# A change to a kernel

A Trainium2 kernel in raw Bass. Each change is traced through the code before it is run; then its result is given, and at the end why.

## The inputs

From the reference program:

~~~python
D_MODEL = 1024
BATCH = 1
SEQ = 1024
DEPTH = 2
DEC_BATCH = 8
DEC_SEQ = 1
PAST_LEN = 512
PAGE_SIZE = 128
N_A_LAYERS = DEPTH // 2
N_B_LAYERS = DEPTH - N_A_LAYERS
CHUNK = 128
CM_EXPAND = 2
CM_WIDTH = CM_EXPAND * D_MODEL
CM_GROUPS = 8
CM_GROUP_DIM = CM_WIDTH // CM_GROUPS
FA_HEAD_DIM = 64
FA_HEADS = D_MODEL // FA_HEAD_DIM
FA_WIDTH = FA_HEADS * FA_HEAD_DIM
Q_BLOCK = 128
DEEPNORM_ALPHA = (2.0 * DEPTH) ** 0.25
DEEPNORM_BETA = (8.0 * DEPTH) ** -0.25
FORGET_BIAS_INIT = 2.0
LN_EPS = 1e-5
kernel_name = 'hybrid_gmlp_fox_yoco_step'
~~~

The reference program's inputs, by name, type and shape:

~~~text
x_prompt: float32 [1, 1024, 1024]
x_sample: float32 [8, 1, 1024]
c_prompt: float32 [1, 1024]
c_sample: float32 [8, 1024]
cache_k: float32 [40, 128, 16, 64]
cache_v: float32 [40, 128, 16, 64]
cache_logf: float32 [40, 128, 16]
page_table: int32 [8, 4]
w_ada: float32 [2, 1024, 3072]
b_ada: float32 [2, 3072]
ln_g: float32 [2, 1024]
ln_b: float32 [2, 1024]
cm_w_in: float32 [1, 1024, 6144]
cm_b_in: float32 [1, 6144]
cm_ln_v_g: float32 [1, 2048]
cm_ln_v_b: float32 [1, 2048]
cm_w_s: float32 [1, 8, 128, 128]
cm_b_s: float32 [1, 8, 128]
cm_w_out: float32 [1, 2048, 1024]
cm_b_out: float32 [1, 1024]
kv_w: float32 [1024, 2064]
kv_b: float32 [2064]
fa_w_in: float32 [1, 1024, 2048]
fa_b_in: float32 [1, 2048]
fa_w_out: float32 [1, 1024, 1024]
fa_b_out: float32 [1, 1024]
~~~

## The kernel

This version passes the check below. Parts that the changes do not touch are left out, as marked.

~~~python
from contextlib import ExitStack
import concourse.bass as bass
from concourse import mybir
F32 = mybir.dt.float32
F32R = mybir.dt.float32r
BF16 = mybir.dt.bfloat16
I32 = mybir.dt.int32
ACT = mybir.ActivationFunctionType
ALU = mybir.AluOpType
AX = mybir.AxisListType
P = 128
D = 1024
KB = D // P
T = 1024
TT = T // P
NS = 8
# ... lines 17 to 19 left out
WB = W // P
H = 16
HD = 64
NP = 4
PAST = NP * P
HALF = 512
ALPHA = 4.0 ** 0.25
# ... lines 27 to 42 left out
def wait(eng, sem, value):
    if isinstance(value, int) and value <= 0:
        return
    eng.wait_ge(sem, value)
def settle(eng, sem):
    eng.sem_inc(sem, 1)
def trunk(nc, units, w_ada0, w_ada, c_t, x_t, cols_d, ws_t, bs_row, ln_rows, table, cache_k, cache_v, cache_f,
          y_out, ys_out, k_out, v_out, f_out, kqv_s_out, vn_out):
    ctx = ExitStack()
    with ctx:
        sems = {}
        def S(name):
            if name not in sems:
                sems[name] = ctx.enter_context(nc.semaphore(name))
            return sems[name]
# ... lines 58 to 110 left out
        KA = at("KA", [P, 2, T], F32R, R1 + 32768)
        QA = at("QA", [P, 2, T], F32R, R1 + 40960)
# ... lines 113 to 129 left out
        r2T = at("r2T", [P, KB, T], F32, R1)
# ... lines 131 to 133 left out
        g_row = at("g_row", [P, D], F32, R3 + 12288)
        b_row = at("b_row", [P, D], F32, R3 + 36864)
        fg2 = at("fg2", [P, 2, HALF], F32, R3 + 16384)
        PZ = at("PZ", [P, NP, NS, 2 * H], F32, R3 + 40960)
        y2_rest = at("y2_rest", [P, KB, T], F32, R1 + 32768)
        pages_y = at("pages_y", [P, KB // 2, 2, T], F32, R2 + 32768)
# ... lines 140 to 153 left out
        fsw = at("fsw", [P, KB // 2, KB, P], F32, R2 + 16384)
        fs_row = at("fs_row", [P, D], F32, R3 + 24576)
# ... lines 156 to 172 left out
        rS = const("rS", [P, KB, NS])
        x1S = const("x1S", [P, KB, 9])
# ... lines 175 to 185 left out
        gS = const("gS", [P, KB, NS])
        lst = const("lst", [P, 2, 6])
        lmv = const("lmv", [P, 2, 2])
        lr = const("lr", [P, 2])
        lnm = const("lnm", [P, 2])
# ... lines 191 to 204 left out
        oS = at("oS", [P, KB, NS], F32, R3 + 12032)
        ptab = const("ptab", [1, NS * NP], I32)
        def col(name, i=None):
            a, n = COLS[name]
            return cols[:, a:a + n] if i is None else cols[:, a + i:a + i + 1]
        def col_at(name, i):
            a, _ = COLS[name]
            return cols[:, bass.ds(a + i, 1)] if not isinstance(i, int) else col(name, i)
        def wide(ap, n):
            return ap.rearrange("p (a o) -> p a o", o=1).broadcast_to([ap.shape[0], ap.shape[1], n])
# ... lines 215 to 217 left out
        def bank(b):
            return ps[b // 2][:, b % 2, :]
        SUMS = {1: 3, 2: 3, 3: 7}
        def pair(n):
            return ps[n][:, :, :].rearrange("p a b -> p (a b)")
# ... lines 223 to 228 left out
        def value_page(n, g):
            if VALUE_SLOT[n] == 3:
                return pages_y[:, g, :, 0:HALF]
            page = pages_r3[:, g, :] if VALUE_SLOT[n] == 2 else pages[:, VALUE_SLOT[n], g, :]
# ... lines 233 to 242 stand in the diff
                   [(b, 1) for b in range(KB - 1, JOINT + 1, -1)] + [(b, q) for q in (2, 3) for b in (JOINT + 1, JOINT)]
        STEPS = len(FA_ORDER)
        def fa_tokens(m):
            q = FA_ORDER[m][1]
            return slice(q * HALF, (q + 1) * HALF) if m < STEPS - 4 else slice(q * QUARTER, (q + 1) * QUARTER)
        def fa_width(m):
            return HALF if m < STEPS - 4 else QUARTER
# ... lines 250 to 254 left out
        FA_RAW = [(U_FA + i) // 2 + 1 for i in range(KB)]
        for i in range(KB, len(FA_BLOCK)):
# ... lines 257 to 264 stand in the diff
        KIND = (0, 1, 2, 3)
        SCALED = (1, 3)
# ... lines 267 to 273 left out
        def peak_out(qt, h):
            return ps[1 + qt % 2][:, h, 0:(qt + 1) * P] if qt < 4 else pair(2 - h)[:, 0:(qt + 1) * P]
        def columns(t):
            return slice(t * P, (t + 1) * P)
        def fa_bank(m):
            return bank(m if m in (2, 3) else m % 2)[:, 0:fa_width(m)]
        def ln_pair(t, n0):
            if n0 == 0:
                return 2 if t == TT - 2 else 1
            return TILE_PAIR[t]
# ... lines 284 to 291 left out
        FORWARD_AT = {0: 0, 2: 1, 5: 2, 8: 3, 11: 4}
# ... lines 293 to 307 left out
        def _(sp):
# ... lines 309 to 447 left out
            for h in range(2):
                rows = slice(h * NS * NP // 2, (h + 1) * NS * NP // 2)
                sp.dma_start(kp2[:, rows, :], scr_k[rows, :, LATE * P:KB * P].rearrange("n t f -> t n f"))\
# ... lines 451 to 456 left out
            def load_fa(i):
                sp.wait_ge(S("lo_ready"), U_FA + FA_PREV[i] + 1)
# ... lines 459 to 465 stand in the diff
                sp.dma_start(xb2[:, m % 2, 0:fa_width(m)], scr_x[FA_ORDER[m][0], :, fa_tokens(m)]).then_inc(S(f"xb2_in{m % 2}"), 16)
                if m == 1:
# ... lines 468 to 471 left out
                if m == 9:
                    sp.wait_ge(S("pages_used"), SCORED)
                    sp.wait_ge(S("d_tr"), 2)
                    sp.dma_start(g_row[:, :], ln_rows[0:1, :].broadcast_to([P, D])).then_inc(S("rows_in"), 16)
                    sp.dma_start(b_row[:, :], ln_rows[1:2, :].broadcast_to([P, D])).then_inc(S("rows_in"), 16)
                if m == 10:
                    load_fa(KB)
# ... lines 479 to 490 stand in the diff
        @block.gpsimd
        def _(pool):
# ... lines 493 to 512 left out
            def norm_v(j):
                wait(pool, S("spatial_done"), j)
                pool.wait_ge(S("v_norm"), 1)
                g.tensor_tensor(vcur[:, :, :], V[:, j, :, :], wide(vr[:, :], P), ALU.mult).then_inc(S("vcur_step"), 1)
                pool.wait_ge(S("vcur_step"), 2 * j + 1)
                g.tensor_tensor(vcur[:, :, :], vcur[:, :, :], wide(vnm[:, :], P), ALU.add)\
# ... lines 519 to 538 left out
            def x_low(t):
                pool.wait_ge(S("x1_hi"), t + 1)
                g.tensor_tensor(x_lo[:, :, t * P:(t + 1) * P], x1f[:, :, x1_columns(t)],
                                x_hi[:, :, t * P:(t + 1) * P].bitcast(F32), ALU.subtract).then_inc(S("x1_ready"), 1)
# ... lines 543 to 548 left out
            def scale(j, q, k0, k1):
# ... lines 550 to 579 left out
            def p_low(j, c):
                half, kt, off, slot, diag = chunk(c)
                for h in range(2):
# ... lines 583 to 585 left out
                    g.tensor_tensor(p_lo[:, r, off:HALF], parg[:, r, off:HALF], p_hi[:, r, off:HALF].bitcast(F32),
                                    ALU.subtract).then_inc(S("p_ready"), 1)
# ... lines 588 to 633 left out
            for n in range(NS):
                if n < 2:
                    pool.wait_ge(S("pages_used"), SCORED - 4 + 4 * n)
                elif n == 2:
                    pool.wait_ge(S("d_step"), 1)
                elif n < 5:
                    pool.wait_ge(S("pages_used"), SCORED + n - 2)
                elif n == 5:
                    pool.wait_ge(S("fa_mm"), FIRST_HALF)
# ... lines 643 to 646 left out
            for b in range(KB // 2):
                pool.dma_start(fsw[:, b, :, :], units[U_FA - WB + b, :, :, :]).then_inc(S("fsw_in"), 16)
            pool.wait_ge(S("pages_used"), SCORED + 6)
            for b in range(KB // 2):
                pool.dma_start(pages_y[:, b, :, 0:HALF], units[U_FA - WB + KB // 2 + b, :, :, :].rearrange("p (a k) c -> p a (k c)", a=2))\
                    .then_inc(S("fsw_in"), 16)
# ... lines 653 to 655 left out
        def _(act):
            A = nc.scalar.activation
            def hi(u, slot, n, free="hl_used", value=None):
                act.wait_ge(S(f"raw_in{slot}"), 16 * n)
                wait(act, S(free), u - 1 if value is None else value)
                A(w_hi[:, slot, :, :], raw[:, slot, :, :], ACT.Copy).then_inc(S("hi_ready"), 1)
            act.wait_ge(S("c_in"), 32)
            A(thc[:, :, :], cT[:, :, :], ACT.Tanh, scale=0.5).then_inc(S("act_step"), 1)
            def m9_out(n):
                act.wait_ge(S("ada0_mm"), n + 1)
                A(m9[:, n % 2, :], bank(6 + n % 2), ACT.Copy).then_inc(S("m9_ready"), 1)
            for q in range(4):
# ... lines 668 to 670 left out
                for k in (2 * q, 2 * q + 1):
                    act.wait_ge(S("hf_ready"), k + 1)
                    A(h_hi[:, k, 0:T], tmps[k % 2][:, 0:T], ACT.Copy).then_inc(S("h_hi_ready"), 1)
                    if k == 2 * q:
                        act.wait_ge(S("hs_ready"), q + 1)
                        A(h_hi[:, k:k + 2, T:TA], hsf[:, k:k + 2, :], ACT.Copy).then_inc(S("act_step"), 1)
                    if k == 1:
                        hi(1, 1, 1, value=0)
            def gelu_v(j, s):
# ... lines 680 to 682 left out
                for t in range(3):
                    last = A(tmps[s][:, t * TH:(t + 1) * TH], third(s, t), ACT.Gelu_apprx_tanh,
                             bias=col_at("b_in", WB + j))
# ... lines 686 to 700 left out
            def y_high(k):
                act.wait_ge(S("y_ready"), k + 1)
                A(y_hi[:, k, :], yT[:, k, :], ACT.Copy).then_inc(S("y_hi_ready"), 1)
            def act_zu(j):
# ... lines 705 to 707 left out
                for t in range(3):
                    last = A(tmp0[:, t * TH:(t + 1) * TH], third(0, t), ACT.Tanh, bias=hbz[:, bass.ds(j, 1)], scale=0.5)
# ... lines 710 to 716 left out
                for t in range(3):
                    last = A(tmp1[:, t * TH:(t + 1) * TH], third(1, t), ACT.Gelu_apprx_tanh, bias=col_at("b_in", j))
# ... lines 719 to 725 left out
            for k in range(WB):
                if k >= 2:
                    y_high(k)
                if k in SPLIT_AT:
                    u = SPLIT_AT[k]
# ... lines 731 to 750 stand in the diff
                    A(lr[:, t % 2:t % 2 + 1], lr[:, t % 2:t % 2 + 1], ACT.Sqrt).then_inc(S("ln_sqrt"), 1)
            def layer_norm_hat(t, n0, dst, free):
# ... lines 753 to 763 stand in the diff
                    act.wait_ge(S(f"scr_x_out{t % 2}"), 16 * (t // 2))
                    act.wait_ge(S("x1_hi"), t - 1)
                    act.wait_ge(S("x1_ready"), t - 1)
                for k in range(KB // 2, KB):
                    last = A(x1f[:, k, x1_columns(t)], pair(2 + t % 2)[:, k * P:(k + 1) * P], ACT.Identity,
                             bias=col("ln_b", k), scale=col("ln_g", k))
                last.then_inc(S("x1f_upper"), 1)
            def x1_hi(t):
# ... lines 772 to 775 left out
                A(x_hi[:, :, t * P:(t + 1) * P], x1f[:, :, x1_columns(t)], ACT.Copy).then_inc(S("x1_hi"), 1)
            def split_hi(j, q):
                u = U_B + 4 * j + q
                slot = (U_B + q) % 2
                if q in SCALED:
                    act.wait_ge(S("w_scaled"), 2 * j + (q + 1) // 2)
                    settle(act, S("settled"))
                    A(w_hi[:, slot, :, :], w_sc[:, slot, :, :], ACT.Copy).then_inc(S("hi_ready"), 1)
                    return
                n = 2 * j + (U_B + q) // 2 + 1
                free = ("hl_used", u - 1) if isinstance(j, int) and 4 * j + q < 2 else ("mm", 12 * j + 3 * q - 3)
                hi(u, slot, n, *free)
            def hat1_act(t):
                layer_norm_hat(t, 0, xhat[:, :, columns(t % 2)], "ln1_back")
            def norm1_act(t):
                layer_norm_root(t, 0)
# ... lines 792 to 795 left out
            for bb in range(2 * KB):
                for s in range(2):
# ... lines 798 to 801 left out
                    if n - 2 in FORWARD_AT:
                        hat1_act(FORWARD_AT[n - 2])
                    if n - 1 in BACK_AT:
                        back1_act(BACK_AT[n - 1])
                    if n - 1 in FORWARD_AT:
                        layer_norm_root(FORWARD_AT[n - 1], 0)
# ... lines 808 to 822 left out
            def z_tanh(j, half):
# ... lines 824 to 829 left out
                A(zth[:, half, :], bank(half), ACT.Tanh, bias=hbz2[:, 0:1], scale=0.5).then_inc(S("z_th2"), 1)
            def evac(j, q, half):
                kind = KIND[q]
                src = bank(half)
                cs = slice(half * HALF, half * HALF + HALF)
                act.wait_ge(S("mm"), 1 if isinstance(j, int) and 12 * j + 3 * q + half == 0 else 12 * j + 3 * q + half + 2)
                if q == 0:
# ... lines 837 to 843 left out
                    dst, bias = kf, col_at("b_kqvz", j)
                elif q == 2:
# ... lines 846 to 850 left out
                    dst, bias = vT, col_at("b_kqvz", 2 * KB + j)
                else:
                    wait(act, S("kq_lo"), 4 * j)
                    act.wait_ge(S("ev_s"), 4 * j + 2)
                    dst, bias = qf, kqvzS[:, 1, j, 8:9]
                settle(act, S("settled"))
                A(dst[:, cs], src, ACT.Identity, bias=bias).then_inc(S("ev_h"), 1)
            def take_sums(j, half):
# ... lines 859 to 863 left out
                A(rc[0:HD, :], bank(6)[HD:P, :], ACT.Copy).then_inc(S("o_sums"), 1)
                A(rc[HD:P, :], bank(7)[0:HD, :], ACT.Copy).then_inc(S("o_sums"), 1)
            def kq_high(j, n):
                tile, src = ((KA, kf), (QA, qf))[n]
# ... lines 868 to 870 left out
                for h in range(2):
                    rows = slice(h * HD, (h + 1) * HD)
                    A(tile[rows, h, :], src[rows, :], ACT.Copy).then_inc(S("kq_hi"), 1)
            def v_hi(j):
# ... lines 875 to 879 left out
                A(Vst[:, 0, :, 0:3:2, :], pair(3).rearrange("p (t h d) -> p t h d", t=TT, h=2), ACT.Copy).then_inc(S("v_hi"), 1)
            def shift(j, half):
# ... lines 882 to 884 left out
                A(mb[:, :, :], ps[1][:, :, :], ACT.Copy).then_inc(S("mb_ready"), 1)
            def probs(j, c):
                half, kt, off, slot, diag = chunk(c)
                for h in range(2):
# ... lines 889 to 891 left out
                    A(parg[:, r, off:HALF], parg[:, r, off:HALF], ACT.Exp, scale=SCALE).then_inc(S("p_exp"), 1)
                    act.wait_ge(S("p_exp"), 24 * j + 2 * c + h + 1)
                    A(p_hi[:, r, off:HALF], parg[:, r, off:HALF], ACT.Copy).then_inc(S("p_hi"), 1)
# ... lines 895 to 899 left out
            A(fe[:, :], fe[:, :], ACT.Exp, scale=-1.0).then_inc(S("act_step"), 1)
            act.wait_ge(S("act_step"), 6)
            A(fe[:, :], fe[:, :], ACT.Ln, bias=1.0).then_inc(S("act_step"), 1)
# ... lines 903 to 907 left out
            def y2_high(k):
# ... lines 909 to 918 left out
                A(y2_hi[:, (k + 6) % KB, :], y2T[:, k, :], ACT.Copy).then_inc(S("y2_hi"), 1)
            def last_y2_high(half):
                cs = slice(half * HALF, half * HALF + HALF)
                act.wait_ge(S("o_step"), 8 * KB - 4 + 4 * half)
                A(y2_hi[:, KB - 3, cs], y2T[:, KB - 1, cs], ACT.Copy).then_inc(S("y2_hi"), 1)
# ... lines 924 to 974 left out
            def tok(n, dst, src):
                act.wait_ge(S("tok_mm"), n)
                A(dst[:, :], pair(src)[0:NS, :], ACT.Copy).then_inc(S("tok_ready"), 1)
            for m in range(STEPS):
                b = FA_ORDER[m][0]
                act.wait_ge(S("fa_mm"), m + 1)
                wait(act, S("r2_ready"), m - 1)
                A(fg2[:, m % 2, 0:fa_width(m)], fa_bank(m), ACT.Identity, bias=gb[:, b:b + 1], scale=g1[:, b:b + 1])\
# ... lines 983 to 991 left out
                if m == 7:
                    act.wait_ge(S("d_tr"), 2)
                    A(PZ[:, :, :, :].rearrange("p a b c -> p (a b) c"), over(ones[:, 0:2 * H].bitcast(F32), NP * NS), ACT.Copy, scale=0.0)\
                        .then_inc(S("pz_zero"), 1)
                    act.wait_ge(S("d_step"), 1)
# ... lines 997 to 1015 stand in the diff
            v = nc.vector
            chain = [0]
            def link(ins):
                chain[0] += 1
                ins.then_inc(S("dve_chain"), 1)
                dve.wait_ge(S("dve_chain"), chain[0])
            def lo(u, slot):
                dve.wait_ge(S("hi_ready"), u + 1)
                v.tensor_tensor(w_lo[:, slot, :, :], raw[:, slot, :, :], w_hi[:, slot, :, :].bitcast(F32), ALU.subtract)\
                    .then_inc(S("lo_ready"), 1)
            def lo_scaled(u, slot):
                dve.wait_ge(S("hi_ready"), u + 1)
                v.tensor_tensor(w_lo[:, slot, :, :], w_sc[:, slot, :, :], w_hi[:, slot, :, :].bitcast(F32), ALU.subtract)\
                    .then_inc(S("lo_ready"), 1)
            dve.wait_ge(S("c_in"), 32)
            dve.wait_ge(S("act_step"), 1)
# ... lines 1032 to 1040 left out
            def first_modulations(q):
                a = 2 * q
                dve.wait_ge(S("m_fold"), q + 1)
                src = bank(6 + q % 2)[:, 0:4 * 9].rearrange("p (s a n) -> p s a n", s=2, n=9)
                v.tensor_tensor(mT[:, a:a + 2, :], src[:, 0, :, :], wide(cols[:, a:a + 2], 9), ALU.add)
                link(v.tensor_tensor(mT[:, 8 + a:10 + a, :], src[:, 1, :, :], wide(cols[:, 8 + a:10 + a], 9), ALU.add))
                link(v.tensor_scalar(one_p[:, a:a + 2], mT[:, 8 + a:10 + a, 8], 1.0, None, ALU.add))
            def h_samples(q):
# ... lines 1049 to 1053 left out
                dve.wait_ge(S("act_step"), q + 2)
                link(v.tensor_tensor(h_lo[:, a:a + 2, T:TA], hsf[:, a:a + 2, :], h_hi[:, a:a + 2, T:TA].bitcast(F32), ALU.subtract))
            def h_low(k):
                dve.wait_ge(S("h_hi_ready"), k + 1)
                v.tensor_tensor(h_lo[:, k, 0:T], tmps[k % 2][:, 0:T], h_hi[:, k, 0:T].bitcast(F32), ALU.subtract)\
# ... lines 1059 to 1084 left out
            def store_v(j, s):
# ... lines 1086 to 1088 left out
                v.tensor_copy(V[:, j, :, :], pair(3).rearrange("p (t c) -> p t c", c=P)).then_inc(S("v_stored"), 1)
# ... lines 1090 to 1137 left out
            v.tensor_tensor(sgS[:, :, :], sgS[:, :, :], wide(col("b_s0"), NS), ALU.add).then_inc(S("vn_s"), 1)
# ... lines 1139 to 1142 left out
            def y_low(k):
                dve.wait_ge(S("y_hi_ready"), k + 1)
                v.tensor_tensor(y_lo[:, k, :], yT[:, k, :], y_hi[:, k, :].bitcast(F32), ALU.subtract).then_inc(S("y_split"), 1)
                if k in SPLIT_AT:
                    lo(SPLIT_AT[k], SPLIT_AT[k] % 2)
            def dve_zu(j):
# ... lines 1149 to 1160 left out
                v.scalar_tensor_tensor(sgm[:, :, :], pair(3).rearrange("p (t c) -> p t c", c=P), col_at("v_g", j),
# ... lines 1162 to 1184 left out
            def gates(layer, bname):
                a = 24 * layer + 16
                link(v.tensor_scalar(g1[:, :], mT[:, a:a + 8, 8], 1.0, None, ALU.add))
                v.tensor_scalar(gS[:, :, :], mT[:, a:a + 8, 0:NS], 1.0, None, ALU.add)
                link(v.tensor_tensor(gb[:, :], g1[:, :], col(bname), ALU.mult))
            dve.wait_ge(S("ada0_mm"), 5)
            link(modulation(bank(6)[:, 0:18], 14 + 2 * WB))
            gates(0, "b_out")
            v.tensor_scalar(one_p[:, :], mT[:, 32:40, 8], 1.0, None, ALU.add).then_inc(S("gate_ready"), 1)
# ... lines 1194 to 1214 stand in the diff
                dve.wait_ge(S("ln1_back"), t + 1)
                if 2 <= t < TT - 1:
                    dve.wait_ge(S(f"scr_x_out{t % 2}"), 16 * (t // 2))
                    dve.wait_ge(S("x1_hi"), t - 1)
                    dve.wait_ge(S("x1_ready"), t - 1)
                for k in range(KB // 2):
                    last = v.tensor_scalar(x1f[:, k, x1_columns(t)], pair(2 + t % 2)[:, k * P:(k + 1) * P],
                                           col("ln_g", k), col("ln_b", k), ALU.mult, ALU.add)
# ... lines 1223 to 1225 left out
            def decode_in():
                residual_s(xS[:, :, :])
                link(sample_norm(2, rS[:, :, :], KB, "ln_g", 0, "ln_b", x1S[:, :, 0:NS]))
                v.tensor_copy(x1S[:, :, 8], mT[:, 24:32, 8])
                v.tensor_copy(hS[:, :, 8], mT[:, 24:32, 8])
                link(v.tensor_scalar(hS[:, :, 0:NS], mT[:, 32:40, 0:NS], 1.0, None, ALU.add))
                link(v.tensor_tensor(hS[:, :, 0:NS], hS[:, :, 0:NS], x1S[:, :, 0:NS], ALU.mult))
                v.tensor_tensor(hS[:, :, 0:NS], hS[:, :, 0:NS], mT[:, 24:32, 0:NS], ALU.add).then_inc(S("s_in"), 1)
            for bb in range(2 * KB):
                for s in range(2):
                    n = 2 * (bb - KB) + s
                    u = U_OUT + 2 * bb + s + 1
                    if u >= U_BOTH:
                        lo(u, u % 2)
# ... lines 1240 to 1246 stand in the diff
                c0, c1 = (0, TE) if bb < KB else (TE, T)
                if bb >= KB:
                    v.tensor_scalar(rS[:, b, :], bank(bb % 2)[:, T - TE:TA - TE], col("b_out", b), None, ALU.add)
# ... lines 1250 to 1259 stand in the diff
                dve.wait_ge(S("mm"), 2 if first else 12 * j + 3 * q + 1)
                settle(dve, S("settled"))
                v.tensor_copy(samp[:, :], bank(4)[:, 0:P] if first else bank(1)[:, 0:P]).then_inc(S("samp_ready"), 1)
            def evac_s(j, q):
                kind = KIND[q]
                dve.wait_ge(S("samp_fold"), 4 * j + q + 1)
                src = bank(5)[:, 0:9] if isinstance(j, int) and 4 * j + q == 0 else bank(1)[:, P:P + 9]
                v.tensor_scalar(kqvzS[:, kind, j, :], src, col_at("b_kqvz", kind * KB + j), None, ALU.add)\
# ... lines 1268 to 1272 left out
            def z_evac(j, half):
                cs = slice(half * HALF, half * HALF + HALF)
# ... lines 1275 to 1280 left out
            def z_gate(j, half):
                cs = slice(half * HALF, half * HALF + HALF)
# ... lines 1283 to 1285 left out
            def v_lo(j):
                dve.wait_ge(S("v_hi"), j + 1)
                settle(dve, S("settled"))
                v.tensor_tensor(Vst[:, 1, :, 0:3:2, :], pair(3).rearrange("p (t h d) -> p t h d", t=TT, h=2),
                                Vst[:, 0, :, 0:3:2, :].bitcast(F32), ALU.subtract)\
                    .then_inc(S("v_hl"), 1)
            def kq_low(j, n):
                tile, src = ((KA, kf), (QA, qf))[n]
                for h in range(2):
                    rows, other = slice(h * HD, (h + 1) * HD), slice((1 - h) * HD, (2 - h) * HD)
                    dve.wait_ge(S("kq_hi"), 4 * j + 2 * n + h + 1)
                    settle(dve, S("settled"))
                    v.tensor_tensor(tile[other, h, :], src[rows, :], tile[rows, h, :].bitcast(F32), ALU.subtract)\
                        .then_inc(S("kq_lo"), 1)
            def y2_low(k):
                dve.wait_ge(S("y2_hi"), k + 1)
                v.tensor_tensor(y2_lo[:, k, :], y2T[:, k, :], y2_hi[:, (k + 6) % KB, :].bitcast(F32), ALU.subtract)\
                    .then_inc(S("y2_split"), 1)
            def last_y2_low(half):
                cs = slice(half * HALF, half * HALF + HALF)
# ... lines 1306 to 1357 left out
            def peak_round(j, half):
# ... lines 1359 to 1361 left out
                for h in range(2):
                    v.tensor_tensor(md[:, h, :].rearrange("p (t q) -> p t q", t=4), over(ident[:, :], 4),
                                    wide(nmin[:, h, 4 * half:4 * half + 4], P), ALU.mult).then_inc(S("nr_ready"), 1)
            def key_decay(j):
                wait(dve, S("arg_ready"), 24 * j)
                src = ccol[:, 2 * j:2 * j + 2, :] if isinstance(j, int) else ccol[:, bass.ds(2 * j, 2), :]
                v.tensor_copy(cph[:, :, :], src).then_inc(S("cph_in"), 1)
# ... lines 1369 to 1402 left out
            def invert(j, half, part):
# ... lines 1404 to 1407 left out
                v.reciprocal(rc[:, ps_], rc[:, ps_]).then_inc(S("o_step"), 1)
# ... lines 1409 to 1436 left out
            dve.wait_ge(S("act_step"), 7)
            v.scalar_tensor_tensor(fp[:, :], fp[:, :], 0.0, fe[:, :], ALU.min, ALU.subtract).then_inc(S("f_step"), 1)
# ... lines 1439 to 1446 left out
            def phase(j, more, keys):
# ... lines 1448 to 1545 left out
                else:
                    for k in range(2, KB - 1):
                        y2_low(k)
                    gates(1, "fa_b_out")
# ... lines 1550 to 1578 left out
            def logits():
                dve.wait_ge(S("d_tr"), 2)
                v.scalar_tensor_tensor(Ld[:, PAST:PAST + 1], dn[:, 2:3], SCALE, cd[:, PAST:PAST + 1], ALU.mult, ALU.subtract)
                link(v.scalar_tensor_tensor(Ld[:, 0:PAST], bank(5), SCALE, cd[:, 0:PAST], ALU.mult, ALU.subtract))
                v.tensor_reduce(dn[:, 0:1], Ld[:, :], AX.X, ALU.max, negate=True).then_inc(S("d_step"), 1)
            def weights():
                dve.wait_ge(S("d_exp"), 1)
                link(v.reciprocal(dn[:, 1:2], dn[:, 1:2]))
                link(v.tensor_scalar(Ld[:, :], Ld[:, :], dn[:, 1:2], None, ALU.mult))
                v.tensor_scalar(pdx[:, :], maskp[:, :], Ld[:, PAST:PAST + 1], None, ALU.mult).then_inc(S("d_step"), 1)
            def spread_weights():
# ... lines 1590 to 1592 left out
                    v.tensor_copy(PZ[:, :, b, (b % 2) * H:(b % 2 + 1) * H], bank(4).rearrange("p (a b) -> p a b", b=P)[:, :, b * H:(b + 1) * H])
                v.tensor_copy(pd[:, :], bank(5)[0:NS, 0:P]).then_inc(S("d_step"), 1)
            def gate_s():
# ... lines 1596 to 1601 stand in the diff
                                wide(hm[:, :], HD), ALU.mult).then_inc(S("d_step"), 1)
            def gated_s():
                dve.wait_ge(S("d_o"), 1)
                v.scalar_tensor_tensor(oS[:, :, :], bank(7)[:, 0:KB * NS].rearrange("p (a b) -> p a b", b=NS), 0.5,
# ... lines 1606 to 1620 stand in the diff
                v.scalar_tensor_tensor(r2T[:, FA_ORDER[m][0], fa_tokens(m)], xb2[:, m % 2, 0:fa_width(m)],
                                       ALPHA, fg2[:, m % 2, 0:fa_width(m)], ALU.mult, ALU.add).then_inc(S("r2_ready"), 1)
                if m in FA_FREED:
# ... lines 1624 to 1641 left out
                if m == 7:
                    weights()
                if m == 8:
# ... lines 1645 to 1670 stand in the diff
            norm_var(3)
            norm_out(3, KB, "ln_g", KB, "ln_b", rS[:, :, :]).then_inc(S("ys_ready"), 1)
        @block.tensor
        def _(pe):
# ... lines 1675 to 1679 left out
            def first_ada(q):
                pe.wait_ge(S(f"ada_in{q}"), 32)
                cs = slice(q % 2 * 2 * P, (q % 2 + 1) * 2 * P)
                for part in range(2):
                    for k in range(KB):
                        rows = slice(32 * (k % 4), 32 * (k % 4) + 32)
                        last = mm(bank(6 + q % 2)[rows, 2 * P * part:2 * P * (part + 1)], sc_pad[:, k, :], ada_first[:, q // 2 + 2 * part, k, cs],
# ... lines 1687 to 1766 left out
            def modulations(j, a):
                pe.wait_ge(S(f"ada_ring_in{a}"), 16 * j + 16)
                for k in range(KB):
                    rows = slice(32 * (k % 4), 32 * (k % 4) + 32)
                    last = mm(bank(4 + a)[rows, TH:TH + P], sc_pad[:, k, :], ada_ring[:, a, k, :], start=k < 4, stop=k >= 4)
                last.then_inc(S("ada_used"), 1)
            def block_zu(j):
# ... lines 1774 to 1786 left out
                for t in range(TT):
                    rhs = wsT[:, g, :] if g is not None else wsT[:, bass.ds(block_zu.g, 1), :].rearrange("p a c -> p (a c)")
                    last = mm(pair(3)[:, t * P:(t + 1) * P], vcur[:, t, :], rhs, start=True, stop=True)
# ... lines 1790 to 1802 left out
            def ln_forward(t, src, n0):
                if n0 == 0 and t == TT - 2:
# ... lines 1805 to 1811 stand in the diff
                    pe.wait_ge(S("r_ready"), KB if t == 0 else 2 * KB)
                for k in range(KB):
                    last = nc.tensor.transpose(pair(ln_pair(t, n0))[:, k * P:(k + 1) * P], src[:, k, t * P:(t + 1) * P], ident[:, :])
                last.then_inc(S("ln_tr"), 1)
            def ln_backward(t):
                pe.wait_ge(S("ln_hat"), t + 1)
                wait(pe, S("x1f_ready"), t - 1)
                wait(pe, S("x1f_upper"), t - 1)
                for k in range(KB):
                    last = nc.tensor.transpose(pair(2 + t % 2)[:, k * P:(k + 1) * P], xhat[:, k, columns(t % 2)], ident[:, :])
# ... lines 1822 to 1863 left out
            def sample_rows(out, slot, src):
                for k in range(KB):
                    rows = slice(32 * (k % 4), 32 * (k % 4) + 9)
# ... lines 1867 to 1898 left out
            for k in range(KB):
# ... lines 1900 to 1905 left out
                if k == 4:
                    sample_rows(bank(4)[:, 0:P], 1, x1S).then_inc(S("mm"), 1)
# ... lines 1908 to 2121 left out
            def decode_weights():
                pe.wait_ge(S("d_step"), 2)
# ... lines 2124 to 2126 left out
            def decode_values(n):
                if n == 0:
                    pe.wait_ge(S("d_step"), 3)
# ... lines 2130 to 2133 left out
                for h in range(2):
                    for g in range(4):
                        rows = slice(2 * H * g, 2 * H * (g + 1))
# ... lines 2137 to 2142 stand in the diff
                    pe.wait_ge(S("fg2_ready"), m - 1)
                    for k in range({2: KB - 1, 3: KB // 2}.get(m, 0), KB):
                        last = fa_step(m, k)
# ... lines 2146 to 2152 left out
                    mm(bank(6)[0:NS, 0:H], fS[:, :], ident[0:H, 0:H], start=True, stop=True).then_inc(S("tok_mm"), 1)
                if m == 6:
                    decode_logits()
# ... lines 2156 to 2163 stand in the diff
                    decode_values(1)
                if 10 <= m <= 12:
# ... lines 2166 to 2187 stand in the diff
                    last = mm(bank(6)[:, b * NS:(b + 1) * NS], fs_row[:, b * P:(b + 1) * P], fold4[:, 0:NS], start=True, stop=True)
            last.then_inc(S("fs_used"), 1)
            sample_sum(3, 0)
            sample_sum(3, 1)
def kernel(**inputs):
# ... lines 2193 to 2223 left out
    cols = np.concatenate([
        feature(x["b_ada"]), feature(x["cm_b_in"][0]), feature(x["cm_b_out"][0]),
        feature(kb[:D]), feature(fb[:D]), feature(kb[D:2 * D]), feature(fb[D:]), feature(b_f),
        feature(x["fa_b_out"][0]), feature(x["ln_g"]), feature(x["ln_b"]),
# ... lines 2228 to 2250 left out
    def rows(a):
# ... lines 2252 to 2260 left out
~~~

## The check

Each version is built for the chip and then run in the instruction-level simulator with its race detector on. The run must end, and the outputs must be finite and agree with the reference within bounds. A version can fail by a data race, a semaphore race, a deadlock, NaN or inf, wrong values, a read of memory that it has not written, or a refusal by the build. The simulator fills memory that was never written with NaN and refuses most reads of bytes that still belong to an earlier tile.

## Change 1, to the kernel above

~~~diff
--- before.py
+++ after.py
@@ -233,10 +233,8 @@
             return page.rearrange("p (a c) -> p a c", a=2)
         def halves(ap):
             return ap.rearrange("p (a c) -> p a c", a=2)
-        def xh2(t):
-            return y2_rest[:, 2 * (t % 2):2 * (t % 2) + 2, 0:HALF]
         def yo(t):
-            return y2_rest[:, 4 + 2 * (t % 2):6 + 2 * (t % 2), 0:HALF]
+            return y2_rest[:, 2 * (t % 3):2 * (t % 3) + 2, 0:HALF]
         JOINT = 3
         QUARTER = HALF // 2
         FA_ORDER = [(b, half) for b in range(JOINT) for half in range(2)] + [(b, 0) for b in range(JOINT, KB)] + \
@@ -257,8 +255,8 @@
             FA_RAW.append(FA_RAW[FA_PREV[i]] + 1)
         FA_FREED = {max(m for m in range(STEPS) if FA_LOAD[m] == FA_PREV[i]): i for i in range(2, len(FA_BLOCK))}
         FIRST_HALF = KB + JOINT
-        TILE_AT = {11: 0, 12: 1, 13: 2, 15: 3, 16: 4, 17: 5}
-        ACT_TILES = (3, 4, 6)
+        TILE_AT = {11: 0, 12: 1, 13: 2}
+        ACT_TILES = (4, 7)
         TILE_PAIR = (1, 1, 1, 1, 2, 1, 0, 2)
         TILE_AFTER = (0, 1, 2, 3, 0, 4, 0, 5)
         SCORED = 4 * KB
@@ -459,7 +457,7 @@
                 fetch(U_FA + FA_BLOCK[i], FA_SLOT[i])
             def store_y(t):
                 sp.wait_ge(S("yo_ready"), t + 1)
-                sp.dma_start(halves(y_out[t * P:(t + 1) * P, :]), yo(t)).then_inc(S(f"y_out{t % 2}"), 16)
+                sp.dma_start(halves(y_out[t * P:(t + 1) * P, :]), yo(t)).then_inc(S(f"y_out{t % 3}"), 16)
             for m in range(STEPS):
                 if m >= 2:
                     sp.wait_ge(S("r2_ready"), m - 1)
@@ -479,12 +477,12 @@
                     load_fa(KB + 1)
                 if m == 13:
                     load_fa(KB + 2)
-                if m in (13, 14, 17):
-                    store_y((13, 14, 17).index(m))
-            for t in range(3, TT):
+                if m in (13, 14, 15, 17):
+                    store_y((13, 14, 15, 17).index(m))
+            for t in range(4, TT):
                 store_y(t)
-            sp.wait_ge(S("y_out0"), 16 * TT // 2)
-            sp.wait_ge(S("y_out1"), 16 * TT // 2)
+            for i in range(3):
+                sp.wait_ge(S(f"y_out{i}"), 16 * len(range(i, TT, 3)))
             sp.wait_ge(S("ys_ready"), 1)
             sp.dma_start(ys_out, rS[:, :, :]).then_inc(S("ys_out"), 16)
             sp.wait_ge(S("ys_out"), 16)
@@ -731,20 +729,19 @@
                     hi(u, u % 2, u // 2 + 1)
             def tile_sums(t):
                 n, mean_t, ssq_t = 7 + 3 * ACT_TILES.index(t), lmv[:, t % 2, 0:1], lmv[:, t % 2, 1:2]
-                src = halves(pair(ln_pair(t, TT)))
+                src, spare = halves(pair(ln_pair(t, TT))), y2_rest[:, 6:8, 0:HALF]
                 act.wait_ge(S("ln_tr"), TT + t + 1)
                 act.wait_ge(S("yo_ready"), t - 1)
-                A(xh2(t), src, ACT.Identity, accum_out=mean_t).then_inc(S("act_step"), 1)
+                A(spare, src, ACT.Identity, accum_out=mean_t).then_inc(S("act_step"), 1)
                 act.wait_ge(S("act_step"), n + 1)
                 A(mean_t, mean_t, ACT.Copy, scale=-1.0 / D).then_inc(S("act_step"), 1)
                 act.wait_ge(S("act_step"), n + 2)
-                A(xh2(t), src, ACT.Square, bias=mean_t, accum_out=ssq_t).then_inc(S("act_step"), 1)
+                A(spare, src, ACT.Square, bias=mean_t, accum_out=ssq_t).then_inc(S("act_step"), 1)
                 act.wait_ge(S("act_step"), n + 3)
                 A(lr[:, t % 2:t % 2 + 1], ssq_t, ACT.Sqrt, bias=eps_col[:, 0:1], scale=1.0 / D).then_inc(S("ln_sqrt"), 1)
-            def sample_rows_act():
-                for h in range(2):
-                    act.wait_ge(S("fs_used"), h + 1)
-                    A(fs_row[:, h * 512:(h + 1) * 512], bank(6 + h), ACT.Copy).then_inc(S("fs_row"), 1)
+            def sample_rows_act(h):
+                act.wait_ge(S("fs_used"), h + 1)
+                A(fs_row[:, h * 512:(h + 1) * 512], bank(6 + h), ACT.Copy).then_inc(S("fs_row"), 1)
             def layer_norm_root(t, n0):
                 if n0 == 0 or t not in ACT_TILES:
                     act.wait_ge(S("ln_var"), n0 + t + 1 - (sum(a < t for a in ACT_TILES) if n0 else 0))
@@ -753,11 +750,8 @@
                 act.wait_ge(S("ln_stat"), n0 + t + 1)
                 wait(act, S(free), t - 1)
                 src = pair(ln_pair(t, n0))
-                A(dst, src.rearrange("p (a b) -> p a b", b=HALF if n0 else P), ACT.Identity, bias=lnm[:, t % 2:t % 2 + 1], scale=lr[:, t % 2:t % 2 + 1])\
+                A(dst, src.rearrange("p (a b) -> p a b", b=P), ACT.Identity, bias=lnm[:, t % 2:t % 2 + 1], scale=lr[:, t % 2:t % 2 + 1])\
                     .then_inc(S("ln_hat"), 1)
-            def layer_norm_act(t, n0, dst, free):
-                layer_norm_root(t, n0)
-                layer_norm_hat(t, n0, dst, free)
             def x1_back_act(t):
                 act.wait_ge(S("ln1_back"), t + 1)
                 if 2 <= t < TT - 1:
@@ -997,19 +991,18 @@
                     A(Ld[:, :], Ld[:, :], ACT.Exp, bias=dn[:, 0:1], accum_out=dn[:, 1:2]).then_inc(S("d_exp"), 1)
                 if m == 9:
                     A(sq[:, 0:KB, :], kqvzS[:, 3, :, 0:NS], ACT.Tanh, scale=0.5).then_inc(S("zs_th"), 1)
-                if m in (11, 12, 13):
-                    layer_norm_act(TILE_AT[m], TT, xh2(TILE_AT[m]), "yo_ready")
+                if m in TILE_AT:
+                    layer_norm_root(TILE_AT[m], TT)
+                if m == 14:
+                    layer_norm_root(3, TT)
                 if m == 15:
-                    tile_sums(3)
+                    tile_sums(4)
+                    layer_norm_root(5, TT)
                 if m == 16:
-                    layer_norm_act(3, TT, xh2(3), "yo_ready")
-                    tile_sums(4)
-            for t in (4, 5):
-                layer_norm_act(t, TT, xh2(t), "yo_ready")
-            tile_sums(6)
-            for t in (6, 7):
-                layer_norm_act(t, TT, xh2(t), "yo_ready")
-            sample_rows_act()
+                    sample_rows_act(0)
+            sample_rows_act(1)
+            layer_norm_root(6, TT)
+            tile_sums(7)
             sqrt_s(3)
         @block.vector
         def _(dve):
@@ -1194,21 +1187,22 @@
             def residual_s(x):
                 link(v.tensor_tensor(rS[:, :, :], rS[:, :, :], gS[:, :, :], ALU.mult))
                 link(v.scalar_tensor_tensor(rS[:, :, :], x, ALPHA, rS[:, :, :], ALU.mult, ALU.add))
-            def tile_scale(t):
-                dve.wait_ge(S("ln_sqrt"), TT + t + 1)
-                link(v.reciprocal(lr[:, t % 2:t % 2 + 1], lr[:, t % 2:t % 2 + 1]))
-                v.tensor_tensor(lnm[:, t % 2:t % 2 + 1], lmv[:, t % 2, 0:1], lr[:, t % 2:t % 2 + 1], ALU.mult).then_inc(S("ln_stat"), 1)
-            def layer_norm_stats(t, n0):
+            def tile_stats(t, n0):
                 dve.wait_ge(S("ln_tr"), n0 + t + 1)
                 for h in range(2):
                     last = v.bn_stats(lst[:, h, :], ps[ln_pair(t, n0)][:, h, :])
                 link(last)
-                wait(dve, S("ln_hat"), n0 + t - 1)
+                if n0 == 0:
+                    wait(dve, S("ln_hat"), t - 1)
                 link(v.bn_aggr(lmv[:, t % 2, :], lst[:, :, :].rearrange("p a b -> p (a b)")))
                 v.tensor_scalar(lr[:, t % 2:t % 2 + 1], lmv[:, t % 2, 1:2], EPS, None, ALU.add)\
                     .then_inc(S("ln_var"), 1)
+            def tile_root(t, n0):
                 dve.wait_ge(S("ln_sqrt"), n0 + t + 1)
                 link(v.reciprocal(lr[:, t % 2:t % 2 + 1], lr[:, t % 2:t % 2 + 1]))
+            def layer_norm_stats(t):
+                tile_stats(t, 0)
+                tile_root(t, 0)
                 v.scalar_tensor_tensor(lnm[:, t % 2:t % 2 + 1], lmv[:, t % 2, 0:1], -1.0, lr[:, t % 2:t % 2 + 1],
                                        ALU.mult, ALU.mult).then_inc(S("ln_stat"), 1)
             def x1_back(t):
@@ -1240,7 +1234,7 @@
                     if n - 1 in BACK_AT:
                         x1_back(BACK_AT[n - 1])
                     if n - 1 in FORWARD_AT:
-                        layer_norm_stats(FORWARD_AT[n - 1], 0)
+                        layer_norm_stats(FORWARD_AT[n - 1])
                 b = bb % KB
                 dve.wait_ge(S("fg_ready"), bb + 1)
                 dve.wait_ge(S(f"xb_in{bb % 2}"), 16 * (bb // 2 + 1))
@@ -1250,10 +1244,10 @@
                 v.scalar_tensor_tensor(rT[:, b, c0:c1], xb[:, bb % 2, c0:c1], ALPHA, fg[:, c0:c1], ALU.mult, ALU.add)\
                     .then_inc(S("r_ready"), 1)
             dve.wait_ge(S("r_ready"), 2 * KB)
-            layer_norm_stats(5, 0)
-            layer_norm_stats(6, 0)
+            layer_norm_stats(5)
+            layer_norm_stats(6)
             split_lo(0, 0)
-            layer_norm_stats(7, 0)
+            layer_norm_stats(7)
             x1_back(5)
             def take_samples(j, q):
                 first = isinstance(j, int) and 4 * j + q == 0
@@ -1596,6 +1590,9 @@
                 link(v.tensor_reduce(hm[:, :], ident[:, :].rearrange("p (b h) -> p h b", h=H), AX.X, ALU.add))
                 dve.wait_ge(S("zs_th"), 1)
                 link(v.scalar_tensor_tensor(sq[:, 0:KB, :], sq[:, 0:KB, :], 1.0, kqvzS[:, 3, :, 0:NS], ALU.add, ALU.mult))
+            def base_s():
+                link(v.tensor_tensor(rS[:, :, :], gS[:, :, :], wide(col("fa_b_out"), NS), ALU.mult))
+                link(v.scalar_tensor_tensor(x1S[:, :, 0:NS], x1S[:, :, 0:NS], ALPHA, rS[:, :, :], ALU.mult, ALU.add))
             def mask_o():
                 dve.wait_ge(S("pages_used"), SCORED + NS)
                 v.tensor_tensor(omask[:, :].rearrange("p (h d) -> p h d", d=HD), pair(3).rearrange("p (h d) -> p h d", d=HD),
@@ -1606,15 +1603,20 @@
                                        sq[:, 0:KB, :], ALU.mult, ALU.mult).then_inc(S("d_step"), 1)
             score_late(0)
             score_late(1)
-            def finish(t):
+            def centre(t):
                 if t == 0:
                     dve.wait_ge(S("rows_in"), 32)
-                dve.wait_ge(S("ln_hat"), TT + t + 1)
-                v.tensor_tensor(xh2(t), xh2(t), halves(g_row[:, :]), ALU.mult).then_inc(S("ln2_mul"), 1)
+                if t >= 3:
+                    dve.wait_ge(S(f"y_out{t % 3}"), 16 * (t // 3))
+                if t in ACT_TILES:
+                    dve.wait_ge(S("act_step"), 9 + 3 * ACT_TILES.index(t))
+                v.scalar_tensor_tensor(yo(t), halves(pair(ln_pair(t, TT))), lmv[:, t % 2, 0:1], halves(g_row[:, :]),
+                                       ALU.add if t in ACT_TILES else ALU.subtract, ALU.mult).then_inc(S("ln2_mul"), 1)
+            def finish(t):
+                tile_root(t, TT)
                 dve.wait_ge(S("ln2_mul"), t + 1)
-                if t >= 2:
-                    dve.wait_ge(S(f"y_out{t % 2}"), 16 * (t // 2))
-                v.tensor_tensor(yo(t), xh2(t), halves(b_row[:, :]), ALU.add).then_inc(S("yo_ready"), 1)
+                v.scalar_tensor_tensor(yo(t), yo(t), lr[:, t % 2:t % 2 + 1], halves(b_row[:, :]), ALU.mult, ALU.add)\
+                    .then_inc(S("yo_ready"), 1)
             for m in range(STEPS):
                 dve.wait_ge(S("fg2_ready"), m + 1)
                 dve.wait_ge(S(f"xb2_in{m % 2}"), 16 * (m // 2 + 1))
@@ -1645,26 +1647,30 @@
                     spread_weights()
                 if m == 9:
                     gate_s()
-                if m in (11, 12, 13):
-                    layer_norm_stats(TILE_AT[m], TT)
+                    base_s()
+                if m in TILE_AT:
+                    tile_stats(TILE_AT[m], TT)
+                    centre(TILE_AT[m])
                     finish(TILE_AT[m])
+                if m == 14:
+                    mask_o()
+                    tile_stats(3, TT)
+                    centre(3)
                 if m == 15:
-                    mask_o()
-                    tile_scale(3)
-                if m == 16:
                     finish(3)
-                    tile_scale(4)
-            gated_s()
-            layer_norm_stats(5, TT)
-            finish(4)
-            finish(5)
-            tile_scale(6)
-            layer_norm_stats(7, TT)
+                    gated_s()
+                    tile_stats(5, TT)
+                    centre(4)
+                    finish(4)
+                    centre(5)
+                    finish(5)
+            tile_stats(6, TT)
+            centre(6)
             finish(6)
+            centre(7)
             dve.wait_ge(S("fs_used"), 3)
-            link(v.tensor_tensor(rS[:, :, :], bank(6)[:, 0:KB * NS].rearrange("p (a b) -> p a b", b=NS),
-                                 wide(col("fa_b_out"), NS), ALU.add))
-            residual_s(x1S[:, :, 0:NS])
+            link(v.tensor_tensor(rS[:, :, :], bank(6)[:, 0:KB * NS].rearrange("p (a b) -> p a b", b=NS), gS[:, :, :], ALU.mult))
+            link(v.tensor_tensor(rS[:, :, :], rS[:, :, :], x1S[:, :, 0:NS], ALU.add))
             norm_sum(rS[:, :, :], KB)
             finish(7)
             norm_square(3, rS[:, :, :], KB, rS[:, :, :])
@@ -1805,7 +1811,9 @@
                     pe.wait_ge(S("x1f_ready"), t - 1)
                     pe.wait_ge(S("x1f_upper"), t - 1)
                 elif n0:
-                    wait(pe, S("ln_hat"), n0 + TILE_AFTER[t])
+                    wait(pe, S("ln2_mul"), TILE_AFTER[t])
+                    if t == TT - 1:
+                        pe.wait_ge(S("ln_sqrt"), n0 + TILE_AFTER[t])
                 else:
                     wait(pe, S("ln_hat"), t - 1 if t == TT - 1 else t)
                 if n0 == 0 and t in (0, TE // P):
@@ -2137,6 +2145,12 @@
                         last = mm(bank(6 + h)[rows, :], PZ[:, p, 2 * g + odd, :], value_page(n, g)[:, h, :],
                                   start=False, stop=n == NS - 1)
                 last.then_inc(S("pages_used"), 1)
+            def sample_out(h):
+                for k in range(KB):
+                    rows = slice(32 * (k % 4), 32 * (k % 4) + NS)
+                    w = fsw[:, :, k, :] if h == 0 else pages_y[:, :, k // 4, (k % 4) * P:(k % 4 + 1) * P]
+                    last = mm(bank(6 + h)[rows, :], oS[:, k, :], w, start=k < 4, stop=k >= 4)
+                last.then_inc(S("fs_used"), 1)
             for m in range(STEPS):
                 if m >= 2:
                     pe.wait_ge(S("lo_ready"), U_FA + FA_LOAD[m] + 1)
@@ -2156,8 +2170,8 @@
                 if m == 8:
                     decode_weights()
                 if m in TILE_AT:
-                    if TILE_AT[m] in (0, 4):
-                        pe.wait_ge(S("r2_ready"), FIRST_HALF if TILE_AT[m] == 0 else STEPS - 2)
+                    if TILE_AT[m] == 0:
+                        pe.wait_ge(S("r2_ready"), FIRST_HALF)
                     ln_forward(TILE_AT[m], r2T, TT)
                 if m == 9:
                     decode_values(0)
@@ -2166,22 +2180,24 @@
                     decode_values(m - 8)
                 if 12 <= m <= 14:
                     decode_values(m - 7)
-                if m == 16:
+                if m == 14:
+                    ln_forward(3, r2T, TT)
+                if m == 15:
                     pe.wait_ge(S("d_step"), 4)
                     for c in range(KB):
                         last = mm(bank(7)[:, c * NS:(c + 1) * NS], omask[:, c * P:(c + 1) * P], maskp[:, :], start=True, stop=True)
                     last.then_inc(S("d_o"), 1)
+                    pe.wait_ge(S("r2_ready"), STEPS - 2)
+                    ln_forward(4, r2T, TT)
+                    ln_forward(5, r2T, TT)
+                if m == 16:
+                    pe.wait_ge(S("d_step"), 5)
+                    pe.wait_ge(S("fsw_in"), 16 * KB)
+                    sample_out(0)
+            sample_out(1)
             pe.wait_ge(S("r2_ready"), STEPS)
             ln_forward(6, r2T, TT)
             ln_forward(7, r2T, TT)
-            pe.wait_ge(S("d_step"), 5)
-            pe.wait_ge(S("fsw_in"), 16 * KB)
-            for h in range(2):
-                for k in range(KB):
-                    rows = slice(32 * (k % 4), 32 * (k % 4) + NS)
-                    w = fsw[:, :, k, :] if h == 0 else pages_y[:, :, k // 4, (k % 4) * P:(k % 4 + 1) * P]
-                    last = mm(bank(6 + h)[rows, :], oS[:, k, :], w, start=k < 4, stop=k >= 4)
-                last.then_inc(S("fs_used"), 1)
             for h in range(2):
                 pe.wait_ge(S("fs_row"), h + 1)
                 for b in range(4 * h, 4 * h + 4):
~~~

### Trace

1. The hunks, in diff order.
 - `xh2` goes. `yo(t)` takes three slots, `y2_rest` indices 0:2, 2:4, 4:6.
 - `TILE_AT` keeps 11, 12, 13. `ACT_TILES` becomes (4, 7).
 - SP: semaphores `y_out0..2`, stores at m = 13, 14, 15, 17, new final waits.
 - ACT: `tile_sums` writes `spare` (indices 6:8). `sample_rows_act` is split. The layer-2 hats go and the roots are re-placed.
 - DVE: `tile_stats`, `tile_root`, `centre` and `base_s` are new and `finish` is rewritten, with a new schedule.
 - PE: `ln_forward` waits on `ln2_mul`, plus `ln_sqrt` for tile 7. `sample_out` is moved to m = 16 and to just after the loop. Tiles 3, 4, 5 move to m = 14 and 15.

2. Step count: `FA_ORDER` has 6 + 5 + 3 + 4 = 18 entries, so `STEPS - 2` is 16. Entries 14 and 15 are quarter 2 of blocks 4 and 3, so `r2_ready` 16 completes tokens 512 to 767. Tiles 4 and 5 are covered. Tiles 0 to 3 need `FIRST_HALF` = 11, which tile 0 waits for.

3. Can the `y_out` counts mix transfers? Tiles 0, 3, 6 use `y_out0`; 1, 4, 7 use `y_out1`; 2, 5 use `y_out2`. `centre(3)` waits `y_out0` >= 16 before rewriting slot 0, and store 3 waits `yo_ready` 4, so it follows that wait. `centre(6)` waits 32, and `centre(7)` waits 32 on `y_out1`. Final waits are 48, 48, 32. Each semaphore has one transfer in flight at a time, so partial increments cannot meet a wait.

4. Root counts. Layer 1 leaves `ln_var` and `ln_sqrt` at 8. Tiles 0 to 3 bring both to 12. `tile_sums(4)` makes `ln_sqrt` 13. Root 5 waits `ln_var` 8+6-1 = 13 and gives `ln_sqrt` 14. Root 6 waits 14 and gives 15. `tile_sums(7)` gives 16. `tile_root(t)` waits 9+t, which names exactly tile t.

5. `act_step` stands at 7 before these tiles, as the old `n = 7` base has it. Tile 4: Identity 8, Copy 9, Square 10. Tile 7: 11, 12, 13. `centre` waits 9 for tile 4 and 12 for tile 7, so the negative mean is complete. ADD with -mean and SUBTRACT with +mean agree. `(x-mean)*g`, then `*rstd + b`, is the old formula reordered.

6. Statistics slots. `tile_sums(4)` writes slot 0 after `yo_ready` 3, so `finish(2)` is over. `tile_stats(6)` rewrites slot 0 after `finish(4)`, which waited for `ln_sqrt` 13, after ACT's Square and Sqrt. `tile_sums(7)` waits `yo_ready` 6, past `finish(5)`. `lnm` has no layer-2 reader any longer. The removed `ln_hat` wait at tile 0 is replaced in effect by `fg2_ready`, incremented by ACT after its layer-1 hats.

7. Does the order of waits close a cycle?
 - m = 14: PE's `ln_forward(3)` needs `ln2_mul` 3, given at DVE m = 13. `mask_o` needs the last `decode_values`, which PE traces before tile 3.
 - m = 15: PE needs `d_step` 4 (DVE m = 14) and `r2_ready` 16 (first work of DVE m = 15). Tile 5 needs `ln2_mul` 4 from `centre(3)`. DVE's `gated_s` needs `d_o`, issued before those tiles. ACT's `tile_sums(4)` needs `ln_tr` 13.
 - m = 16: `sample_out(0)` needs `d_step` 5, given by `gated_s`.
 - SP's store 2 at m = 15 needs `yo_ready` 3 and frees `centre(5)`.
 - Tail: tile 7 waits `ln2_mul` 5 and `ln_sqrt` 13. DVE's `finish(7)` needs ACT's tile 7.
 No cycle appears among the printed lines.

8. PSUM writes. Tiles 0, 1, 2, 3, 5 share pair 1, and `TILE_AFTER` gives 0, 1, 2, 3, 4 centred tiles before each. Tile 6 enters banks 0 and 1 after `r2_ready` 18. Bank 6 is rewritten after `mask_o`, bank 7 after `gated_s`, both below `d_step` 5. The bias product into bank 6 follows `fs_row`. Tile 7 overwrites banks 4 and 5 only after `centre(4)` and after ACT's Square of tile 4, by `ln_sqrt` 13.

9. `base_s` makes `x1S = ALPHA*x1S + gS*b`, linked. The end forms `bank6*gS + x1S`, algebraically the former residual. Printed reads of the unscaled `x1S` are earlier.

10. The first half of `fs_row` (all of it R3+24576 to R3+28672) is now written at ACT m = 16, before the last attention-output step. It misses `fg2` (to R3+20480), `b_row` and `PZ`. Placements of `xb2`, `omask` and `pages_r3` are left out. The decode readers lie behind `d_step` 5; for `xb2` nothing printed decides, and no fault is assumed.

11. Are the two readers of tile 4's banks ordered? ACT issues `A(spare, src, ACT.Square, bias=mean_t, accum_out=ssq_t)` after `act_step` 9. DVE's `centre(4)` reads `halves(pair(ln_pair(t, TT)))`, also pair 2, after `act_step` 9. Square completes as 10, for which `centre(4)` does not wait. `finish(4)` has the `ln_sqrt` wait, but it follows `centre(4)`.

12. Tile 7 repeats it: Square and `centre(7)` are both released by `act_step` 12, on banks 4 and 5, all 128 partitions. No other semaphore lies between them. PSUM in the Trainium skill states that ScalarE and VectorE on the same bank and quadrant at once raise `PSUM_COLLISION`, reads against reads included, with wrong data for the readers. The old code read a tile's pair on ACT for both sums and the hat, so this overlap is new. `ln_forward`'s extra `ln_sqrt` wait protects against the PE write, not against the DVE read.

13. Operand legality: `centre` has one PSUM tensor, one SBUF tensor and a `[P,1]` scalar, within the VectorE limit. Views are `[P, 2, 512]` throughout.

14. Weighing. Counts, slots, values and progress all close. The unordered reads of banks 4 and 5 stand on every schedule for tiles 4 and 7. Tile 4 is met first, and tile 7 is released most tightly. The remaining doubt is whether the detector counts two reads as a bank conflict. The forecast is a PSUM bank conflict between ACT's Square and DVE's `centre`.

Verdict before the run: it fails with a data race (chance of passing: 46 in 100).

### Result

The version failed with a data race.

~~~text
PsumBankConflict: PSUM bank conflict (core 0): DVE READ(bank45) and the earlier Activation READ(bank45) both use PSUM bank 4, partitions 0-31, and nothing orders them: the earlier instruction is Activation instruction #960 and engine DVE is only synchronized with Activation instructions through #959.
Prior Instruction I-3667 : ACT Activation wait:S[act_step]>=9 out=[dt.float32@y2_rest_111_set+6144:[[8192, 128], [1024, 2], [1, 512]], dt.float32@lmv_162_set+1:[[4, 128], [1, 1]]] in=[dt.float32@bank45_set:[[1024, 128], [1, 1024]], dt.float32@lmv_162_set:[[4, 128], [1, 1]], 1, 0] func=ActivationFunctionType.Square  update:S[act_step]++1
Current Instruction I-6112 : DVE TensorScalarPtr wait:S[act_step]>=9 out=[dt.float32@y2_rest_111_set+2048:[[8192, 128], [1024, 2], [1, 512]]] in=[dt.float32@bank45_set:[[1024, 128], [1, 1024]], dt.float32@lmv_162_set:[[4, 128], [1, 1]], dt.float32@g_row_107_set:[[1024, 128], [1, 1024]]] op0=AluOpType.add reverse0=False op1=AluOpType.mult reverse1=False apply_transpose=False is_tensor_scalar_addr=False is_scalar_tensor_tensor=True is_tensor_tensor_scan=False negate_second_output=False  update:S[ln2_mul]++1
~~~

## Trying a fix

Steps 11 and 12 found it: Activation #960, I-3667, is tile 4's Square, completing `act_step` 10, while DVE's `centre(4)`, I-6112, waits only for 9 (#959) on bank45. A repair can wait for Square, 10 and 13; one shared line in `centre` covers both tiles.

~~~diff
--- before.py
+++ after.py
@@ -1610,5 +1610,5 @@
                     dve.wait_ge(S(f"y_out{t % 3}"), 16 * (t // 3))
                 if t in ACT_TILES:
-                    dve.wait_ge(S("act_step"), 9 + 3 * ACT_TILES.index(t))
+                    dve.wait_ge(S("act_step"), 10 + 3 * ACT_TILES.index(t))
                 v.scalar_tensor_tensor(yo(t), halves(pair(ln_pair(t, TT))), lmv[:, t % 2, 0:1], halves(g_row[:, :]),
                                        ALU.add if t in ACT_TILES else ALU.subtract, ALU.mult).then_inc(S("ln2_mul"), 1)
~~~

With base 7 and three increments a tile, the waits become 10 for tile 4 and 13 for tile 7, so each Square has finished reading banks 4 and 5 before `centre` reads them. Square needs nothing from `centre` of its own tile, so no cycle forms. The values stay the same. The remaining risk is a second fault hidden behind the first, chiefly the earlier `fs_row` write over tiles whose placement is left out. Chance of passing: 85 in 100.

The patched version passed the check.

The pass confirms that waiting for Square's completion, 10 for tile 4 and 13 for tile 7, closes the fault, and the `fs_row` risk did not show; the patched version was not run on a chip. The patch cures and gives up only the forbidden overlap of Square with `centre`. By the code, `ln_forward`'s `ln_sqrt` wait for tile 7 now adds nothing for banks 4 and 5.

## Why change 1 failed

The PSUM page of the Trainium skill decides the case: two engines on one bank and quadrant collide, reads against reads included. It measured a ScalarE read with a VectorE read as `PSUM_COLLISION`, status 1004, with mostly wrong data. A chip is therefore open to harm when the reads overlap. Before the change, only ACT read the banks of an ACT tile; DVE's `finish` read `xh2` in SBUF, after `ln_hat`.

The trace in hindsight. Step 11 decided it. Step 8 mislabels one product: the matmul into bank 6 after `fs_row` multiplies `fs_row` by `fold4` and adds no bias; DVE brings the bias in, in `base_s`. The order it states still holds. The result settles the doubt in step 14: the checker does count two reads as a bank conflict, and tile 4 is met first. Step 12's tile 7 pair is the same fault by the code, though no run reported it; the patched version mends it through the same line. Step 10 left the placements of `xb2`, `omask` and `pages_r3` open because their lines are left out; the patched version keeps that schedule and passed the check. The absence of a cycle in step 7 rested on printed lines only, and the pass supports it for the patched version.

To carry over. When a read of a PSUM tile moves from ScalarE to VectorE, check that it is ordered, before or after, against every ScalarE access to the same bank and quadrant, and not merely after the value it consumes. Two engines that read one bank and quadrant at the same time also collide.
